# A change to a kernel

A Trainium2 kernel in raw Bass. Each change is traced through the code before it is run; then its result is given, and at the end why.

## The inputs

From the reference program:

~~~python
D_MODEL = 1024
BATCH = 1
SEQ = 256
DEPTH = 2
HEAD_DIM = 64
MLA_HEADS = 6
MLA_NOPE = 64
MLA_ROPE = 32
MLA_V = 64
MLA_Q_RANK = 256
MLA_KV_RANK = 128
ROPE_THETA = 10000.0
MLA_Q_BLOCK = 128
MOBA_HEADS = 6
MOBA_BLOCK = 256
MOBA_TOPK = 3
MOBA_Q_CHUNK = 32
DIL_PATTERNS = ((128, 1), (512, 4), (2048, 16))
DIL_GROUP_HEADS = 4
DIL_HEADS = DIL_GROUP_HEADS * len(DIL_PATTERNS)
N_ALIBI = DIL_HEADS + MOBA_HEADS
N_BRANCHES = 3
D_FF = 2816
NORM_EPS = 1e-6
NEG_INF = -1e30
MLA_IN = MLA_Q_RANK + MLA_KV_RANK + MLA_ROPE
MOBA_IN = 3 * MOBA_HEADS * HEAD_DIM
DIL_IN = 3 * DIL_HEADS * HEAD_DIM
GATE_IN = N_BRANCHES * D_MODEL
IN_COLS = MLA_IN + MOBA_IN + DIL_IN + GATE_IN
MLA_OUT = MLA_HEADS * MLA_V
MOBA_OUT = MOBA_HEADS * HEAD_DIM
DIL_OUT = DIL_GROUP_HEADS * HEAD_DIM
CHUNK = 64
Q_BLOCK = 128
LN_EPS = 1e-5
DEEPNORM_ALPHA = (2 * DEPTH) ** 0.25
DEEPNORM_BETA = (8 * DEPTH) ** -0.25
FFN_RES = 0.5
H_A = 8
HD_A = 64
ROT_A = HD_A // 4
ROPE_THETA_2 = 500000.0
H_B = 16
def setup_inputs(seed=0):
    out = dict(first_inputs(seed))
    for name, value in second_inputs(seed + 1).items():
        if name != "x":
            out[name + "_2"] = value
    return out
def setup_inputs(seed=0):
    import zlib
    import numpy as np
    out = dict(_drawn_inputs(seed))
    spreads = {}
    factors = {'ffn1_norm': 8.0,
     'mix_norm': 8.0,
     'q_norm': 8.0,
     'kv_norm': 8.0,
     'ffn2_norm': 8.0,
     'final_norm': 19.848,
     'gate_bias_2': 8.0,
     'diff_lambda_2': 6.29,
     'diff_subln_g_2': 33.563,
     'ssm_conv_b_2': 8.0,
     'ssm_A_log_2': 28.864,
     'ssm_D_2': 29.92,
     'ssm_norm_g_2': 26.24}
    for name, (base, spread) in spreads.items():
        noise = np.random.default_rng([zlib.crc32(name.encode()), seed]).standard_normal(out[name].shape)
        drawn = base * np.exp(spread * noise) if base else spread * noise
        out[name] = jnp.asarray(drawn.astype(out[name].dtype))
    for name, factor in factors.items():
        out[name] = (out[name] * factor).astype(out[name].dtype)
    return out
~~~

## The kernel

This version passes the check below. Parts that the changes do not touch are left out, as marked.

~~~python
import math
from collections import deque
from contextlib import ExitStack
import numpy as np
import concourse.bass as bass
from concourse import mybir
F32 = mybir.dt.float32
F32R = mybir.dt.float32r
ACT = mybir.ActivationFunctionType
ALU = mybir.AluOpType
AX_X = mybir.AxisListType.X
D = 1024
# ... lines 13 to 23 left out
def plan():
# ... lines 25 to 30 left out
    def ffn(key, l, gate, up, shift, down):
        for c in range(NCH):
            gemm((key, "up", l, c), (l,), 8,
                 [(gate, 256 * c, 256 * c + 256), (up, shift + 256 * c, shift + 256 * c + 256)])
        gemm((key, "down", l), (l,), 22, [(down, 0, 1024)])
# ... lines 36 to 66 left out
        for key, at in (("qa", QA), ("ka", KA), ("va", VA), ("qc", QC), ("kc", KC), ("vc", VC)):
# ... lines 68 to 83 left out
    out, at = [], 0
# ... lines 85 to 97 left out
    for i, (key, width, kts) in enumerate(plan()):
# ... lines 99 to 139 left out
class Signals:
# ... lines 141 to 146 left out
    def mark(self, kind, *key, by=1):
        self.n[kind] += by
        assert not self.sure or self.value[(kind, key)] == self.n[kind]
        self.value[(kind, key)] = self.n[kind]
        return self.sems[kind], by
    def at(self, kind, *key):
        return self.sems[kind], self.value[(kind, key)] if self.sure else 0
    def last(self, kind):
        return self.sems[kind], self.n[kind]
# ... lines 156 to 158 left out
    def wait_ge(self, sem, v):
        if self.seen.get(sem.name, 0) < v:
            self.seen[sem.name] = v
            self.e.wait_ge(sem, v)
class Counting:
    def step(self, *_, **__):
        return self
    wait_ge = then_inc = matmul = transpose = activation = preload_act_table_set = step
# ... lines 167 to 173 left out
    def put(self, buf, *events):
        self.free.append((buf, events))
class Halves:
    def __init__(self, name, hi, lo, nk):
        self.name, self.H, self.L, self.gen = name, hi, lo, 0
# ... lines 179 to 182 left out
        self.xt, self.H, self.L, self.nk, self.outs, self.free = xt, xt.H, xt.L, nk, outs, free
def memory(nc, ctx):
# ... lines 185 to 188 left out
    def halves(name, nk, scope=ctx):
# ... lines 190 to 204 left out
    def ffn(block):
        with ExitStack() as ph:
            halves("hT" + block, 22, ph)
            many("h" + block, 2, [128, 2, 256], F32, ph)
            sbuf("row" + block, [128, 256], F32, ph)
# ... lines 210 to 243 left out
    ffn("2")
    with ExitStack() as ph:
# ... lines 246 to 264 left out
        halves("oT2", 8, ph)
    return m
class Order:
    def __init__(self, m):
# ... lines 269 to 271 left out
        self.main, self.aux = Ring(m["ps"][0:4]), Ring(m["ps"][4:8])
        self.u, self.loaded, self.split, self.on_pool = 0, 0, [0, 0], set()
        self.lo_of, self.used_up = {}, {}
        self.fibers, self.chain = deque(), deque()
        self.stat_at = 0
        self.stage = -1
        self.x_free = [(("x0",),), (("x1",),)]
# ... lines 279 to 285 stand in the diff
        self.steps.append(step)
    def stat(self, n):
        if self.stat_at + n > 512:
            self.stat_at = 0
        a = self.m["stat"][:, self.stat_at:self.stat_at + n]
        self.stat_at += n
        return a
    def col(self, name, l, n, at=0):
# ... lines 294 to 304 left out
    def ahead(self):
        while self.loaded < len(self.blocks) and (self.loaded < NRAW or
                                                  self.blocks[self.loaded - NRAW][0][-1][0] in self.lo_of):
            self.load()
    def halve(self, part):
        i = self.split[part]
        b, off, n = self.where[i]
        raw = self.m["raw"][b % NRAW][:, off:off + n]
        hi, lo = self.m["whi"][i % NHL][:, 0:n], self.m["wlo"][i % NHL][:, 0:n]
        if part == 0:
            self.do("hi", i, b, hi, raw)
        else:
            self.lo_of[i] = ("lo_p" if i in self.on_pool else "lo", i)
            self.do(self.lo_of[i][0], i, lo, raw, hi)
        self.split[part] += 1
        self.ahead()
# ... lines 321 to 326 stand in the diff
        assert self.pieces[i][0] == key, (self.pieces[i][0], key)
        self.ahead()
        for part, upto in ((0, self.u + NHL), (1, self.u + NHL - 1)):
            while self.split[part] < min(len(self.pieces), upto):
                self.halve(part)
        assert self.split[1] > i
# ... lines 333 to 336 left out
    def background(self):
        while self.chain:
# ... lines 339 to 348 left out
    def drain(self):
        while self.fibers or self.chain:
            self.background()
    def spawn(self, fiber):
        next(fiber)
        self.fibers.append(fiber)
    def two(self):
        (a, f), (b, g) = self.main.get(), self.main.get()
        return [a, b], [f, g]
    def one(self):
        a, f = self.main.get()
        return [a], [f, f]
    def rows(self, i, t, job):
        self.do("rows", i, t, job, self.lo_of[i], [job.xt.ready[kt][t] for _, kt, _ in self.pieces[i][2]])
    def gemm(self, key, xt, nk, outs, free, mid=None, pre=None, post=None):
# ... lines 364 to 367 left out
        for _ in range(total - late):
            i = self.take(key)
            for t in (0, 1):
                self.rows(i, t, job)
                done[t] = ("mm", i, t)
            self.done()
        if late:
            for j in range(late):
# ... lines 376 to 378 left out
                self.rows(i, 0, job)
                done[0] = ("mm", i, 0)
            if post and key[0] not in ("f1", "f2", "o1"):
                self.relieve()
            mid(done[0])
            for j in range(late):
                if post and j == late - 1:
                    post()
                i = self.take(key)
                self.rows(i, 1, job)
# ... lines 389 to 391 left out
    def gemm_w(self, key, xt, nk, outs, free):
        job = Job(xt, nk, outs, free)
        seen = 0
        while seen < nk:
# ... lines 396 to 401 left out
    def to_T(self, src, after, nk, xt, gain=None):
        for k in range(0, nk, 2):
            n = min(2, nk - k)
            ps, free = self.aux.get()
            key = (xt.name, xt.gen, k)
            self.do("to_T", key, src, after, ps, free, xt, k, n, gain, xt.free)
# ... lines 408 to 410 left out
        xt.gen += 1
        return ("tr", *key)
    def turn(self, src, after, t, ks, xt, gain=None):
        for k in (ks, ks + 2):
            ps, free = self.aux.get()
            key = (xt.name, xt.gen, k, t)
            self.do("turn", key, src, after, ps, free, xt, k, t, gain, xt.free)
            for j in (0, 1):
                xt.ready[k + j][t] = ("xlo", *key)
            self.aux.put(ps, ("xlo", *key))
        return ("tr", *key)
    def mean_square(self, e, t, halves):
        r = self.stat(1)
# ... lines 424 to 467 stand in the diff
        self.do("vrow", i, self.vr_n[i], VROWS.index(name), self.vr_free[i])
        self.vr_n[i] += 1
        self.vr_free[i] = ()
# ... lines 471 to 477 stand in the diff
            self.vr_free[i] += (("xn", e, t, 1),)
            return self.turn_x(e, t)
# ... lines 480 to 506 stand in the diff
        hT, ring, row = m["hT" + block], Ring(m["h" + block]), m["row" + block]
        xt = m["xT"]
        def silu(c, t, h, h_free, bank, tok):
            self.do("silu", s, c, t, h, h_free, bank, tok, self.rstd[t])
            self.main.put(bank, ("gated", s, c, t))
# ... lines 512 to 518 left out
        def glu(c, h, h_free, banks, tok, scaled):
            for b in banks:
                self.main.put(b, ("gated", s, c, 0))
# ... lines 522 to 529 left out
        banks, free = self.two()
        h, h_free = ring.get()
        def mid(tok):
            silu(0, 0, h, h_free, banks[0], tok)
            self.between()
# ... lines 535 to 538 left out
        scaled = self.rstd[0] is not None
        for c in range(1, NCH):
            if c == 2:
                for _ in (0, 1):
                    self.main.free.append(self.aux.free.popleft())
# ... lines 544 to 548 left out
            if c == 1 and scaled:
                ps, ps_free = self.aux.get()
                self.do("scale_row", s, row, tuple(self.rstd), ps, ps_free, self.row_free)
# ... lines 552 to 554 left out
        xt.free = (tok,)
        (b01, n01), (b23, n23) = self.two(), self.two()
        for _ in (0, 1):
            self.aux.free.append(self.main.free.popleft())
# ... lines 559 to 603 stand in the diff
        return [b for b, _ in banks]
    def scores(self, key, ps, scale, bias, bias_there, nm, den, sms, slope=1.0):
        sm, sm_free = sms.get()
        self.do("scores", key, ps, sm, sm_free, scale, slope, bias, bias_there, nm)
# ... lines 608 to 626 left out
    def normed(self, key, view, den, n, ps, after):
        self.do("normed", key, view, den, n, ps, self.stat(2), after)
        self.aux.put(ps, ("copy_v", "o", *key))
        return ("copy_v", "o", *key)
    def mixer1(self, l, then):
        self.stage += 1
        m, xt = self.m, self.m["xT"]
# ... lines 634 to 638 left out
        nmd, dnd = self.stat(24), self.stat(24)
        def heads():
            items = [("mo", h) for h in range(6)] + [("di", h) for h in range(12)]
            probs, turned, banks = {}, {}, {}
            rows = [slice(0, 64), slice(64, 128)]
# ... lines 644 to 698 left out
        banks, free = self.two()
# ... lines 700 to 725 left out
        def mla_heads():
            ring = Ring(m["qkT"])
            turned, probs, pT = {}, {}, {}
# ... lines 729 to 788 left out
        xt.free = (toks[1],)
# ... lines 790 to 794 left out
        xt = self.m["xT"]
# ... lines 796 to 822 left out
    def mixer2(self, l, then):
        self.stage += 1
        m, xt = self.m, self.m["xT"]
# ... lines 826 to 844 left out
        tok = ("mm", i, 1)
# ... lines 846 to 923 left out
        def rope_chunk(name, n, base):
            banks, free = self.two()
            toks = self.gemm((name, l, n), xt, 8, [[(b, 0, 512)] for b in banks], free)
            def post():
# ... lines 928 to 1046 left out
        self.fibers.append(heads_c())
        gate = {}
        for c in range(6):
# ... lines 1050 to 1053 left out
            for t in (0, 1):
                self.do("gate2", l, c, t, G[:, t, 512 * c:512 * c + 512], banks[t],
                        row[:, 512 * (c % 2):512 * (c % 2) + 512], toks[t], there, fence3)
                self.main.put(banks[t], ("merge", "gate2", l, c, t))
            if c % 2:
                self.vr_free[i] = (("merge", "gate2", l, c, 0), ("merge", "gate2", l, c, 1))
            if c == 3:
                ob_there = self.to_T([ob[:, t, :] for t in (0, 1)], fence2[0:2], 8, oT, self.col("ssm_norm_g_2", l, 8))
        self.drain()
        xt.free = (toks[1],)
# ... lines 1064 to 1071 left out
        next(f)
        self.fibers.append(f)
        self.to_T([oa[:, t, :] for t in (0, 1)], (("vec", "oa", l, 7), ("vec", "gs", l)), 8, xt,
                  gsub.broadcast_to([128, 8]))
# ... lines 1076 to 1082 stand in the diff
        self.load()
        self.do("begin", 1)
# ... lines 1085 to 1091 stand in the diff
        for l in (0, 1):
            self.ffn("f1", l, self.enter_rms(3 * l + 1, self.col("mix_norm", l, 8)))
            self.mixer1(l, self.enter_scaled(3 * l + 2, self.col("ffn2_norm", l, 8)))
            if l == 0:
                self.ffn("f2", l, self.enter_scaled(3, self.col("ffn1_norm", 1, 8)))
        self.vr_free = [self.fence, self.fence]
        self.do("tables2", self.fence)
# ... lines 1099 to 1112 stand in the diff
def bc(ap, n):
    return ap.unsqueeze(2).broadcast_to([ap.shape[0], ap.shape[1], n])
def bc1(ap, n):
    return ap.unsqueeze(1).broadcast_to([ap.shape[0], n, ap.shape[1]])
def halves_of(ap):
    return [ap[:, 512 * n:512 * n + 512] for n in (0, 1)]
# ... lines 1119 to 1123 left out
def sync_program(engine, sg, m, steps, dram):
    sp, e, at, mark = Lane(engine), engine, sg.at, sg.mark
    blocks = place_pieces()
    offs = [0]
    for _, used in blocks:
        offs.append(offs[-1] + 128 * used)
    x, wpack, cols, rows, vrows, ident_d, bias_d, msk_d, rope_d, scratch, out = dram
    def begin(part):
        if part == 0:
            e.dma_start(m["ident"][:, :], ident_d).then_inc(*mark("id", by=16))
        e.dma_start(m["x"][part][:, :], x[0, 128 * part:128 * part + 128, :]).then_inc(*mark(f"x{part}", by=16))
        if part == 0:
            e.dma_start(m["cols"][:, :], cols).then_inc(*mark("col", by=16))
    def load(b, freed):
        for f in freed:
            sp.wait_ge(*at(*f))
        used = blocks[b][1]
        e.dma_start(m["raw"][b % NRAW][:, 0:used],
                    wpack[offs[b]:offs[b] + 128 * used].rearrange("(p c) -> p c", p=128)
                    ).then_inc(*mark(f"w{b % NRAW}", b, by=16))
    def tables1():
        e.dma_start(m["rope1"][:, :, :], rope_d[:, :, 0:64]).then_inc(*mark("rope1", by=16))
        e.dma_start(m["causal"][:, :], bias_d[4]).then_inc(*mark("causal", by=16))
        e.dma_start(m["dist"][:, :, :], bias_d[0:4].rearrange("n p c -> p n c")).then_inc(*mark("dist", by=16))
    def tables2(fence):
        sp.wait_ge(*at(*fence[0]))
        e.dma_start(m["strict"][:, :], bias_d[5]).then_inc(*mark("strict", by=16))
        e.dma_start(m["chunk"][:, :], bias_d[6]).then_inc(*mark("chunk", by=16))
        e.dma_start(m["rope2"][:, :, :], rope_d[:, :, 64:96]).then_inc(*mark("rope2", by=16))
    def vrow(i, n, row, freed):
        for f in freed:
            sp.wait_ge(*at(*f))
        e.dma_start(m["vr"][i][:, :], vrows[row:row + 1, :].broadcast_to([128, D])).then_inc(*mark(f"vr{i}", n, by=16))
    def rows_in(l, fence):
        sp.wait_ge(*at(*fence[0]))
        e.dma_start(m["rw"][:, :], rows[l:l + 1, :].broadcast_to([128, 272])).then_inc(*mark("rw", l, by=16))
        e.dma_start(m["decay"][0][:, 3, :], msk_d).then_inc(*mark("tri", l, by=16))
    def sums(l, q):
        e.dma_start(m["sums"][q % 2][:, :, :],
                    scratch[l, 4 * q:4 * q + 4, :].unsqueeze(0).broadcast_to([128, 4, 256])
                    ).then_inc(*mark(f"ar{q % 2}", l, q, by=16))
    def dt_sums(l, _):
        sp.wait_ge(*at("vec", "arow", l))
        e.dma_start(scratch[l], m["decay"][0][0:16, 2, 0:256]).then_inc(*mark("scr", l, by=16))
        sp.wait_ge(*at("scr", l))
        sums(l, 0)
        sums(l, 1)
    def decay_add(l, q):
# ... lines 1172 to 1184 stand in the diff
def tensor_program(engine, sg, m, steps, *_):
    pe, e, at, mark = Lane(engine), engine, sg.at, sg.mark
    pieces, ident = plan(), m["ident"]
    def rows(i, t, job, lo_there, ready):
        _, w, kts = pieces[i]
# ... lines 1190 to 1195 left out
        for j, (_, kt, _) in enumerate(kts):
            pe.wait_ge(*at(*ready[j]))
            for n, (xs, ws) in enumerate(((job.H, hi), (job.H, lo), (job.L, hi))):
                for bank, c0, c1 in job.outs[t]:
                    made = e.matmul(bank[:, 0:c1 - c0], xs[:, kt, sl], ws[:, j * w + c0:j * w + c1],
                                    start=kt == 0 and n == 0, stop=kt == job.nk - 1 and n == 2)
        made.then_inc(*mark("mm", i, t))
    def columns(i, job, lo_there, ready):
        _, w, kts = pieces[i]
# ... lines 1205 to 1210 left out
        for j, (_, kt, _) in enumerate(kts):
            for there in ready[j]:
                pe.wait_ge(*at(*there))
            for c, out in enumerate(job.outs):
                o = j * w + 128 * c
                for n, (ws, xs) in enumerate(((hi, job.H), (hi, job.L), (lo, job.H))):
                    made = e.matmul(out, ws[:, o:o + 128], xs[:, kt, :], start=kt == 0 and n == 0 and c % 2 == 0,
# ... lines 1218 to 1220 left out
        _, w, kts = pieces[i]
# ... lines 1222 to 1226 left out
        for _, kt, _ in kts:
# ... lines 1228 to 1244 left out
    def turn(key, src, after, ps, free, xt, k, t, *_):
        for f in (*free, *after):
            pe.wait_ge(*at(*f))
        for j in (0, 1):
            made = transpose(ps[:, 128 * j:128 * j + 128], src[:, 128 * (k + j):128 * (k + j) + 128])
        made.then_inc(*mark("tr", *key))
# ... lines 1251 to 1307 left out
        for _, free in banks:
            for f in free:
                pe.wait_ge(*at(*f))
        for (_, qT, kT), (ps, _) in zip(heads, banks):
            e.matmul(ps[:, 0:128], qT[:, 0:128], kT[:, 0:128], start=True, stop=True)
        for (key, qT, kT), (ps, _) in zip(heads, banks):
# ... lines 1314 to 1356 left out
def scalar_program(engine, sg, m, steps, *_):
    act, e, at, mark = Lane(engine), engine, sg.at, sg.mark
# ... lines 1359 to 1374 left out
    def turn(key, src, after, ps, free, xt, k, t, gain, xfree):
        act.wait_ge(*at("tr", *key))
        for f in xfree:
            act.wait_ge(*at(*f))
        sl = slice(128 * t, 128 * t + 128)
        if gain is None:
            made = e.activation(xt.H[:, k:k + 2, sl], ps[:, 0:256].rearrange("p (a b) -> p a b", a=2), ACT.Copy)
        else:
            for j in (0, 1):
                made = e.activation(xt.H[:, k + j, sl], ps[:, 128 * j:128 * j + 128], ACT.Copy,
                                    scale=gain[:, k + j:k + j + 1])
        made.then_inc(*mark("xhi", *key))
# ... lines 1387 to 1409 left out
    def mean_square(en, t, halves, xn_free, ss, ms, r):
        for f in xn_free:
            act.wait_ge(*at(*f))
        for n in (0, 1):
            act.wait_ge(*at(*halves[n]))
            made = e.activation(halves_of(m["xn"][:, t, :])[n], halves_of(m["x"][t])[n], ACT.Square,
                                accum_out=ss[:, n:n + 1])
        made.then_inc(*mark("sumsq", en, t))
    def silu(s, c, t, h, h_free, bank, tok, rstd):
# ... lines 1419 to 1423 left out
        else:
            act.wait_ge(*at(*rstd[1]))
# ... lines 1426 to 1447 left out
    def bank_out(there, out, bank, after):
        if there[0] == "copy_a":
            for f in after:
                act.wait_ge(*at(*f))
            e.activation(out, bank, ACT.Copy).then_inc(*mark(*there))
# ... lines 1453 to 1466 left out
    def dil_weights(l, nmd, dnd, lg, ls, *rest):
# ... lines 1468 to 1470 left out
        e.activation(lg, dnd, ACT.Ln).then_inc(*mark("act", "dil_ln", l))
# ... lines 1472 to 1477 left out
    def z_out(l, n, t, bank, tok, xn_free):
# ... lines 1479 to 1481 left out
        e.activation(halves_of(m["xn"][:, t, :])[n], bank[:, :], ACT.Silu).then_inc(*mark("gate", "z", l, n, t))
    def scalars(l, nlam, gsub, aneg, sd, es, fence):
        act.wait_ge(*at("vec", "lam_dot", l))
        e.activation(es, sd, ACT.Exp).then_inc(*mark("act", "lam_e", l))
        act.wait_ge(*at("col"))
# ... lines 1487 to 1528 left out
    def rope2(name, l, n, t, bank, tok, buf, free):
# ... lines 1530 to 1532 left out
        e.activation(buf[:, :], bank[:, :], ACT.Copy).then_inc(*mark("copy_a", "rope2", name, l, n, t))
# ... lines 1534 to 1571 left out
def vector_program(engine, sg, m, steps, *_):
    dve, e, at, mark, last = Lane(engine), engine, sg.at, sg.mark, sg.last
    sub, add, mul, amax, amin = ALU.subtract, ALU.add, ALU.mult, ALU.max, ALU.min
    def step(made):
        made.then_inc(*mark("vec", "step", sg.n["vec"]))
        dve.wait_ge(*last("vec"))
    def lo(i, out, raw, hi):
        dve.wait_ge(*at("hi", i))
        e.tensor_tensor(out, raw, hi.bitcast(F32), sub).then_inc(*mark("lo", i))
    def to_T(key, src, after, ps, free, xt, k, nk, gain, xfree):
        dve.wait_ge(*at("xhi", *key))
        if gain is None:
            hi = xt.H[:, k:k + nk, :].rearrange("p a b -> p (a b)")
            made = e.tensor_tensor(xt.L[:, k:k + nk, :].rearrange("p a b -> p (a b)"), ps[:, 0:256 * nk],
                                   hi.bitcast(F32), sub)
        else:
            for j in range(nk):
                made = e.scalar_tensor_tensor(out=xt.L[:, k + j, :], in0=ps[:, 256 * j:256 * j + 256],
                                              scalar=gain[:, k + j:k + j + 1], in1=xt.H[:, k + j, :].bitcast(F32),
                                              op0=mul, op1=sub)
        made.then_inc(*mark("xlo", *key))
    def turn(key, src, after, ps, free, xt, k, t, gain, xfree):
        dve.wait_ge(*at("xhi", *key))
        sl = slice(128 * t, 128 * t + 128)
        if gain is None:
            made = e.tensor_tensor(xt.L[:, k:k + 2, sl], ps[:, 0:256].rearrange("p (a b) -> p a b", a=2),
                                   xt.H[:, k:k + 2, sl].bitcast(F32), sub)
        else:
            for j in (0, 1):
                made = e.scalar_tensor_tensor(out=xt.L[:, k + j, sl], in0=ps[:, 128 * j:128 * j + 128],
                                              scalar=gain[:, k + j:k + j + 1], in1=xt.H[:, k + j, sl].bitcast(F32),
                                              op0=mul, op1=sub)
        made.then_inc(*mark("xlo", *key))
    def turn_h(s, c, h, ps, free, hT):
        dve.wait_ge(*at("xhi", "h", s, c))
        hi = hT.H[:, 2 * c:2 * c + 2, :].rearrange("p a b -> p (a b)")
        e.tensor_tensor(hT.L[:, 2 * c:2 * c + 2, :].rearrange("p a b -> p (a b)"), ps[:, :], hi.bitcast(F32), sub
                        ).then_inc(*mark("xlo", "h", s, c))
    def mean_square(en, t, halves, xn_free, ss, ms, r):
        dve.wait_ge(*at("sumsq", en, t))
        step(e.tensor_scalar(ms, ss[:, 0:1], ss[:, 1:2], 1.0 / D, add, mul))
        e.tensor_scalar(ms, ms, 1e-6, None, add).then_inc(*mark("msq", en, t))
    def rms(en, t, r):
        dve.wait_ge(*at("rstd", en, t))
        for n in (0, 1):
            e.tensor_scalar(halves_of(m["xn"][:, t, :])[n], halves_of(m["x"][t])[n], r, None, mul
                            ).then_inc(*mark("xn", en, t, n))
    def final(en, t, r, row, there):
        dve.wait_ge(*at("rstd", en, t))
        dve.wait_ge(*at(*there))
        for n in (0, 1):
# ... lines 1623 to 1646 stand in the diff
        e.tensor_scalar(m["x"][t][:, :], m["x"][t][:, :], ALPHA, None, mul).then_inc(*mark("vec", "alpha", en, t))
    def silu(s, c, t, h, h_free, bank, tok, rstd):
        dve.wait_ge(*at("silu", s, c, t))
        if rstd is None:
            made = e.tensor_tensor(h[:, t, :], h[:, t, :], bank[:, 256:512], mul)
        else:
            made = e.scalar_tensor_tensor(out=h[:, t, :], in0=bank[:, 256:512], scalar=rstd[0], in1=h[:, t, :],
                                          op0=mul, op1=mul)
        made.then_inc(*mark("gated", s, c, t))
    def scale_gate(s, c, h, h_free, bank, tok, row):
# ... lines 1657 to 1660 left out
        e.tensor_tensor(h[:, :, :], bank[:, :].rearrange("p (a b) -> p a b", a=2), bc1(row[:, :], 2), mul
# ... lines 1662 to 1666 left out
            e.tensor_tensor(h[:, :, :], h[:, :, :], bc1(row[:, :], 2), mul).then_inc(*mark("scaled", "h", s, c))
            dve.wait_ge(*at("scaled", "h", s, c))
        e.tensor_tensor(h[:, :, :], h[:, :, :], up, mul).then_inc(*mark("gated", s, c, 0))
    def halve_h(s, c, h, hT):
# ... lines 1671 to 1683 stand in the diff
        dve.wait_ge(*at(*bias_there))
        for f in sm_free:
            dve.wait_ge(*at(*f))
        e.scalar_tensor_tensor(out=sm[:, :], in0=ps[:, 0:384], scalar=scale / slope, in1=bias, op0=mul, op1=add
# ... lines 1688 to 1690 left out
        made = e.tensor_reduce(nm[:, 1:2], sm[:, 128:384], AX_X, amax, negate=True)
        if slope != 1.0:
            step(made)
            made = e.tensor_scalar(nm, nm, slope, None, mul)
        made.then_inc(*mark("nmax", *key))
    def normed(key, view, den, n, ps, r, after):
        dve.wait_ge(*at(*after))
        step(e.reciprocal(r, den))
# ... lines 1699 to 1706 left out
    def dil_weights(l, nmd, dnd, lg, ls, mx, tot, ex, w):
# ... lines 1708 to 1711 left out
        step(e.tensor_tensor(ls, lg, nmd, sub))
        step(e.tensor_reduce(v3(mx), v4h(ls), AX_X, amax))
        for g in range(3):
            made = e.tensor_tensor(v4(ls)[:, :, g, :], v4(ls)[:, :, g, :], v3(mx), sub)
        made.then_inc(*mark("vec", "dil_ls", l))
        dve.wait_ge(*at("act", "dil_e", l))
        step(e.tensor_reduce(v3(tot), v4h(ex), AX_X, add))
        for g in range(3):
            made = e.tensor_tensor(v4(ls)[:, :, g, :], v4(dnd)[:, :, g, :], v3(tot), mul)
        step(made)
        step(e.reciprocal(lg, ls))
        e.tensor_tensor(w, ex, lg, mul).then_inc(*mark("vec", "dil_w", l))
    def dil_sum(l, w):
# ... lines 1725 to 1733 left out
        e.tensor_tensor(o4, o4, o3[2], add).then_inc(*mark("vec", "dil_o", l))
    def rope(dst, src, t, h, products, sums):
# ... lines 1736 to 1743 left out
        e.tensor_tensor(dst[:, :, 16:32], a3[:, :, 16:32], b3[:, :, 0:16], add).then_inc(*mark(*sums))
    def latents(l, banks, toks, ss, ms, r, fence):
# ... lines 1746 to 1756 left out
        for t in (0, 1):
            dve.wait_ge(*at("rstd", "lat", l, t))
# ... lines 1759 to 1761 left out
    def bank_out(there, out, bank, after):
        if there[0] == "copy_v":
            for f in after:
                dve.wait_ge(*at(*f))
            e.tensor_copy(out, bank).then_inc(*mark(*there))
# ... lines 1767 to 1776 left out
    def merge(key, l, i, n, t, a, g, bank, tok, gate, plus, free):
# ... lines 1778 to 1787 left out
        if i == 2:
            dve.wait_ge(*at("merge", key, l, i, n, t))
            dve.wait_ge(*at("merge_p", key, l, n, t))
            e.tensor_tensor(a, a, g, add).then_inc(*mark("vec", "merged", key, l, n, t))
    def scalars(l, nlam, gsub, aneg, sd, es, fence):
# ... lines 1793 to 1797 left out
        e.tensor_reduce(sd, d3, AX_X, add).then_inc(*mark("vec", "lam_dot", l))
        lam_init = 0.8 - 0.6 * math.exp(-0.3 * l)
        dve.wait_ge(*at("act", "lam_e", l))
        e.tensor_scalar(nlam, es[:, 1:2], es[:, 0:1], -lam_init, sub, add).then_inc(*mark("vec", "nlam", l))
# ... lines 1802 to 1804 left out
        e.tensor_scalar(aneg[0:16, :], aneg[0:16, :], -1.0, None, mul).then_inc(*mark("vec", "an", l))
# ... lines 1806 to 1810 left out
    def dt_sums(l, aneg):
# ... lines 1812 to 1825 left out
        e.tensor_scalar(crow[:, 0, :], arow[:, 0:128], -1.0, None, mul).then_inc(*mark("vec", "crow0", l))
        e.tensor_scalar(crow[:, 4, :], arow[:, 128:256], -1.0, None, mul).then_inc(*mark("vec", "crow4", l))
# ... lines 1828 to 1834 left out
        e.tensor_scalar(crow[:, 3, :], crow[:, 2, :], tot[2], None, add).then_inc(*mark("vec", "crow", l))
# ... lines 1836 to 1838 left out
    def conv_rest(l, ct, src, acc, second):
        w = COLS[("ssm_conv_w_2", l)] + 4 * ct
        dve.wait_ge(*at("act", "conv_first", l, second))
# ... lines 1842 to 1871 left out
    def ssd_out(l, q, ps):
        dve.wait_ge(*at("att", "ssd", l, q))
        dve.wait_ge(*at("pool", "xd", l, 7, 1))
        for t in (0, 1):
            o = m["ob"][:, t, 256 * q:256 * q + 256]
            e.tensor_tensor(o, o, ps[:, 256 * t:256 * t + 256], add).then_inc(*mark("vec", "ssd_sum", l, q, t))
            dve.wait_ge(*at("vec", "ssd_sum", l, q, t))
            dve.wait_ge(*at("gate", "z", l, q // 2, t))
            e.tensor_tensor(o, o, m["xn"][:, t, 256 * q:256 * q + 256], mul).then_inc(*mark("vec", "ssd_y", l, q, t))
    def ssd_norm(l, t, ss, ms, r):
        dve.wait_ge(*at("sumsq", "ob", l, t))
        e.tensor_scalar(ms, ss, 1.0 / 512, 1e-5, mul, add).then_inc(*mark("msq", "ob", l, t))
        dve.wait_ge(*at("rstd", "ob", l, t))
# ... lines 1885 to 1889 left out
    def rope2(name, l, n, t, bank, tok, buf, free):
# ... lines 1891 to 1895 left out
        if rotated:
            dve.wait_ge(*at(*rotated.pop()))
# ... lines 1898 to 1901 left out
        e.tensor_tensor(d3[:, :, 8:16], a3[:, :, 8:16], b3[:, :, 0:8], add).then_inc(*mark("vec", "rot", name, l, n, t))
# ... lines 1903 to 1916 left out
    def oa_out(l, h, ps, ss, ms, r, jb, free):
        dve.wait_ge(*at("sumsq", "oa", l, h))
        e.tensor_scalar(ms, ss, 1.0 / 128, 1e-5, mul, add).then_inc(*mark("msq", "oa", l, h))
        dve.wait_ge(*at("rstd", "oa", l, h))
        e.tensor_tensor(m["oa"][:, :, 128 * h:128 * h + 128], ps[:, 0:256].rearrange("p (t d) -> p t d", t=2),
                        bc(r, 128), mul).then_inc(*mark("vec", "oa", l, h))
    def stick_scores(l, h, ps, z, z_free, w, w_free):
# ... lines 1924 to 1927 left out
        e.scalar_tensor_tensor(out=z[:, :], in0=ps[:, 0:384], scalar=0.125, in1=m["strict"][:, :], op0=mul, op1=add
                               ).then_inc(*mark("scores", "c", l, h))
    def stick(l, h, z, w):
        dve.wait_ge(*at("act", "soft", l, h))
        step(e.scalar_tensor_tensor(out=w[:, :], in0=z[:, :], scalar=0.0, in1=w[:, :], op0=amax, op1=add))
        dve.wait_ge(*at("vec", "zero"))
        for c, n in ((0, 128), (128, 256)):
            wv = w[:, c:c + n][:, ::-1]
            made = e.tensor_tensor_scan(wv, wv, m["zero"][:, 0:n], 0.0, add, add)
        step(made)
        e.tensor_tensor(z[:, :], z[:, :], w[:, :], sub).then_inc(*mark("vec", "stick", l, h))
    def gate2(l, c, t, g, bank, row, tok, there, fence):
# ... lines 1940 to 1942 left out
        e.tensor_tensor(g, bank[:, :], row, add).then_inc(*mark("merge", "gate2", l, c, t))
# ... lines 1944 to 1946 left out
    run(engine, steps, {
        "lo": lo, "to_T": to_T, "turn": turn, "turn_h": turn_h, "mean_square": mean_square, "rms": rms,
        "final": final, "layernorm": layernorm, "alpha": alpha, "silu": silu, "scale_gate": scale_gate, "glu": glu, "halve_h": halve_h, "add_x": add_x, "scores": scores,
# ... lines 1950 to 1955 left out
def gpsimd_program(engine, sg, m, steps, *_):
    pool, e, at, mark = Lane(engine), engine, sg.at, sg.mark
    def begin(part):
        if part == 0:
            e.memset(m["phalf"][:, :], -0.5).then_inc(*mark("half"))
    def root(r, var, *key):
        pool.wait_ge(*at("half"))
        pool.wait_ge(*at("msq", *key))
# ... lines 1964 to 1970 stand in the diff
            root(r[t], ms[:, 2 * t:2 * t + 2], "lat", l, t)
    def ssd_norm(l, t, ss, ms, r):
        root(r, ms, "ob", l, t)
    def oa_out(l, h, ps, ss, ms, r, jb, free):
# ... lines 1975 to 1978 left out
    def merge(key, l, i, n, t, a, g, *_):
        if i == 1:
            pool.wait_ge(*at("merge", key, l, 0, n, t))
            pool.wait_ge(*at("merge", key, l, 1, n, t))
            e.tensor_tensor(a, a, g, ALU.add).then_inc(*mark("merge_p", key, l, n, t))
# ... lines 1984 to 2000 left out
    run(engine, steps, {"begin": begin, "mean_square": mean_square, "layernorm": layernorm, "latents": latents,
                        "ssd_norm": ssd_norm, "oa_out": oa_out, "lo_p": lo_p, "merge": merge, "conv_out": conv_out,
                        "decay_cb": decay_cb})
def bass_two_blocks(nc: bass.Bass, *dram):
    with ExitStack() as ctx:
        m = memory(nc, ctx)
        sg = Signals({k: ctx.enter_context(nc.semaphore(f"s_{k}")) for k in
# ... lines 2008 to 2045 left out
def kernel(**inputs):
# ... lines 2047 to 2055 left out
    at = 0
# ... lines 2057 to 2074 left out
    rows = _np.concatenate([a["diff_lambda_2"].reshape(2, 256), a["ssm_D_2"]], axis=1)
# ... lines 2076 to 2085 left out
    scratch = nc.dram_tensor("scratch", (2, 16, 256), _mybir.dt.float32, kind="Internal").ap()
# ... lines 2087 to 2090 left out
~~~

## The check

Each version is built for the chip and then run in the instruction-level simulator with its race detector on. The run must end, and the outputs must be finite and agree with the reference within bounds. A version can fail by a data race, a semaphore race, a deadlock, NaN or inf, wrong values, a read of memory that it has not written, or a refusal by the build. The simulator fills memory that was never written with NaN and refuses most reads of bytes that still belong to an earlier tile.

## Change 1, to the kernel above

~~~diff
--- before.py
+++ after.py
@@ -279,7 +279,7 @@
         self.xn_free = ()
         self.rstd = [None, None]
         self.row_free = ()
-        self.later, self.second, self.early = [], None, False
+        self.later, self.second, self.early = [], [], 0
         self.fence = ()
         self.vr_at, self.vr_n, self.vr_free = 0, [0, 0], [(), ()]
     def do(self, *step):
@@ -321,6 +321,9 @@
     def relieve(self):
         self.on_pool |= {self.u + NHL - 1, self.u + NHL + 1, self.u + NHL + 2}
         if self.split[0] > self.split[1] == self.u + NHL - 1:
+            self.halve(1)
+    def catch_up(self):
+        if self.split[0] > self.split[1]:
             self.halve(1)
     def take(self, key, j=0):
         i = self.u + j
@@ -424,44 +427,44 @@
         self.do("mean_square", e, t, halves, self.xn_free, self.stat(2), self.stat(1), r)
         self.rstd[t] = (r, ("rstd", e, t))
     def enter_scaled(self, e, gain):
-        def f(t, halves):
+        def f(t, halves, _=None):
             self.mean_square(e, t, halves)
-            self.early = True
-            def turned():
-                xt = self.m["xT"]
-                for n in (0, 1):
-                    a = self.turn(self.m["x"][t][:, :], (halves[n], ("id",), ("col",)), t, 4 * n, xt, gain)
-                xt.gen += t
-                self.x_free[t] = (*halves, a)
-            return turned
+            self.early = 2
+            xt = self.m["xT"]
+            def turned(n):
+                a = self.turn(self.m["x"][t][:, :], (halves[n], ("id",), ("col",)), t, 4 * n, xt, gain)
+                if n:
+                    xt.gen += t
+                    self.x_free[t] = (*halves, a)
+            return [lambda: turned(0), lambda: turned(1)]
         return f
     def enter_rms(self, e, gain):
-        def f(t, halves):
+        def f(t, halves, _=None):
             self.mean_square(e, t, halves)
             self.do("rms", e, t, self.rstd[t][0])
             self.rstd[t] = None
             self.x_free[t] = (*halves, ("xn", e, t, 0), ("xn", e, t, 1))
-            self.early = False
-            def turned():
-                xt = self.m["xT"]
-                for n in (0, 1):
-                    b = self.turn(self.m["xn"][:, t, :], (("xn", e, t, n), ("id",), ("col",)), t, 4 * n, xt, gain)
-                xt.gen += t
-                self.xn_free = (b,)
-            return turned
+            self.early = 2
+            xt = self.m["xT"]
+            def turned(n):
+                b = self.turn(self.m["xn"][:, t, :], (("xn", e, t, n), ("id",), ("col",)), t, 4 * n, xt, gain)
+                if n:
+                    xt.gen += t
+                    self.xn_free = (b,)
+            return [lambda: turned(0), lambda: turned(1)]
         return f
     def turn_x(self, e, t):
-        self.early = False
-        def turned():
-            xt = self.m["xT"]
-            for n in (0, 1):
-                b = self.turn(self.m["x"][t][:, :], (("xn", e, t, n), ("id",)), t, 4 * n, xt)
-            xt.gen += t
-            def scale_x():
-                self.do("alpha", e, t, b)
-                self.x_free[t] = (("vec", "alpha", e, t),)
-            self.later.append(scale_x)
-        return turned
+        self.early = 1
+        xt = self.m["xT"]
+        def turned(n):
+            b = self.turn(self.m["x"][t][:, :], (("xn", e, t, n), ("id",)), t, 4 * n, xt)
+            if n:
+                xt.gen += t
+                def scale_x():
+                    self.do("alpha", e, t, b)
+                    self.x_free[t] = (("vec", "alpha", e, t),)
+                self.later.append(scale_x)
+        return [lambda: turned(0), lambda: turned(1)]
     def vrow(self, name):
         i = self.vr_at % 2
         self.vr_at += 1
@@ -471,7 +474,7 @@
         return self.m["vr"][i], i, (f"vr{i}", self.vr_n[i] - 1)
     def enter_final(self, e):
         row, i, there = self.vrow("final")
-        def f(t, halves):
+        def f(t, halves, _=None):
             self.mean_square(e, t, halves)
             self.do("final", e, t, self.rstd[t][0], row, there)
             self.rstd[t] = None
@@ -480,27 +483,28 @@
         return f
     def enter_ln(self, e, g, b):
         (lg, ig, tg), (lb, ib, tb) = self.vrow(g), self.vrow(b)
-        def f(t, halves):
-            self.do("layernorm", e, t, halves, self.stat(12), self.stat(2), self.stat(1), self.stat(1),
+        def f(t, halves, banks):
+            self.do("layernorm", e, t, halves, banks, self.stat(12), self.stat(2), self.stat(1), self.stat(1),
                     lg, tg, lb, tb)
             for i in (ig, ib):
                 self.vr_free[i] += (("xn", e, t, 1),)
+            for n in (0, 1):
+                self.main.put(banks[n], ("xn", e, t, n))
             self.x_free[t] = (("xn", e, t, 0), ("xn", e, t, 1))
             self.rstd[t] = None
             return self.turn_x(e, t)
         return f
     def between(self, *_):
-        if self.second:
-            self.second()
-        self.second = None
+        while self.second:
+            self.second.pop(0)()
     def between_early(self):
-        if self.early:
-            self.between()
+        for _ in range(self.early):
+            self.second.pop(0)()
     def run_later(self):
         for f in self.later:
             f()
         self.later = []
-    def ffn(self, key, l, then):
+    def ffn(self, key, l, then, in_psum=False):
         self.stage += 1
         s, m = self.stage, self.m
         block = "1" if s < 5 else "2"
@@ -559,45 +563,52 @@
         banks = [b01, b23]
         turned = []
         def update(t, tok):
-            self.do("add_x", s, t, (0, 1), banks[t], 0.5, tok, self.x_free[t])
-            for n in (0, 1):
-                self.main.put(banks[t][n], ("xnew", s, t, n))
-            return then(t, [("xnew", s, t, n) for n in (0, 1)])
+            self.do("add_x", s, t, (0, 1), banks[t], 0.5, tok, self.x_free[t], in_psum)
+            if not in_psum:
+                for n in (0, 1):
+                    self.main.put(banks[t][n], ("xnew", s, t, n))
+            return then(t, [("xnew", s, t, n) for n in (0, 1)], banks[t])
         def post():
-            if self.early:
-                turned.pop()()
+            for _ in range(self.early):
+                turned.pop(0)()
         toks = self.gemm((key, "down", l), hT, 22, [[(b, 512 * n, 512 * n + 512) for n, b in enumerate(bs)]
                                                     for bs in banks],
                          [(*n01[0], *n01[1]), (*n23[0], *n23[1])],
-                         lambda tok: turned.append(update(0, tok)), post=post)
+                         lambda tok: turned.extend(update(0, tok)), post=post)
         self.fence = (toks[1],)
-        if turned:
-            turned[0]()
+        for f in turned:
+            f()
+        self.catch_up()
         self.second = update(1, toks[1])
-    def product_out(self, key, l, then, half):
+    def product_out(self, key, l, then, half, in_psum=False):
         s = self.stage
         new = [[("xnew", s, t, n) for n in (0, 1)] for t in (0, 1)]
+        rows = [[], []]
         for n in (0, 1):
             banks, free = self.two()
             turned = []
             def update(t, tok):
-                self.do("add_x", s, t, (n,), [banks[t]], half, tok, self.x_free[t])
-                self.main.put(banks[t], ("xnew", s, t, n))
+                self.do("add_x", s, t, (n,), [banks[t]], half, tok, self.x_free[t], in_psum)
+                rows[t].append(banks[t])
+                if not in_psum:
+                    self.main.put(banks[t], ("xnew", s, t, n))
             def mid(tok):
                 update(0, tok)
-                turned.append(then(0, new[0]))
+                turned.extend(then(0, new[0], rows[0]))
             def post():
-                if self.early:
-                    turned.pop()()
+                for _ in range(self.early):
+                    turned.pop(0)()
             toks = self.gemm((key, l, n), self.m["xT"], 8, [[(b, 0, 512)] for b in banks], free, mid if n else None,
                              post=post)
             self.fence = (toks[1],)
             if n == 0:
                 update(0, toks[0])
-            elif turned:
-                turned[0]()
+            else:
+                for f in turned:
+                    f()
+                self.catch_up()
             update(1, toks[1])
-        self.second = then(1, new[1])
+        self.second = then(1, new[1], rows[1])
     def qk(self, heads, after):
         banks = [self.aux.get() for _ in heads]
         self.do("qk", heads, after, banks)
@@ -1076,7 +1087,7 @@
         third = lambda: self.to_T([oc[:, t, :] for t in (0, 1)], (("copy_v", "o", "c", l, 15),), 8, oT)
         self.branches("br2", l, [(1, 8), (0, 8), (2, 8)], [oT, xt, oT], G, gate, [ob[:, t, :] for t in (0, 1)],
                       (ob_there,), third, 0.0)
-        self.product_out("o2", l, then(), 1.0)
+        self.product_out("o2", l, then(), 1.0, True)
     def build(self):
         m = self.m
         self.do("begin", 0)
@@ -1085,7 +1096,8 @@
         self.ahead()
         self.do("tables1")
         enter = self.enter_scaled(0, self.col("ffn1_norm", 0, 8))
-        enter(0, [("x0",)] * 2)()
+        for f in enter(0, [("x0",)] * 2):
+            f()
         for part in (0, 1):
             self.halve(part)
         self.second = enter(1, [("x1",)] * 2)
@@ -1099,14 +1111,14 @@
         self.ffn("f2", 1, self.enter_final(6))
         for l in (0, 1):
             e = 7 + 3 * l
-            self.ffn("F1", l, self.enter_ln(e, (l, "ln1_g"), (l, "ln1_b")))
+            self.ffn("F1", l, self.enter_ln(e, (l, "ln1_g"), (l, "ln1_b")), True)
             self.mixer2(l, lambda: self.enter_ln(e + 1, (l, "ln2_g"), (l, "ln2_b")))
             last = self.enter_ln(e + 2, (l, "ln3_g"), (l, "ln3_b"))
-            def store(t, halves):
-                last(t, halves)
-                return lambda: self.do("store", t)
-            self.ffn("F2", l, store if l else last)
-        self.second()
+            def store(t, halves, banks):
+                last(t, halves, banks)
+                return [lambda: self.do("store", t, 0), lambda: self.do("store", t, 1)]
+            self.ffn("F2", l, store if l else last, True)
+        self.between()
         self.do("end")
         assert self.u == len(self.pieces)
         return self.steps
@@ -1172,13 +1184,12 @@
         if q < 2:
             sp.wait_ge(*at("vec", "decay_add", l, q))
             sums(l, q + 2)
-    def store(t):
-        sp.wait_ge(*at("xn", 12, t, 0))
-        sp.wait_ge(*at("xn", 12, t, 1))
-        e.dma_start(out[0, 128 * t:128 * t + 128, :], m["x"][t][:, :]).then_inc(*mark("out", t, by=16))
+    def store(t, n):
+        sp.wait_ge(*at("xn", 12, t, n))
+        e.dma_start(out[0, 128 * t:128 * t + 128, 512 * n:512 * n + 512], halves_of(m["x"][t])[n]
+                    ).then_inc(*mark("out", t, n, by=16))
     def end():
-        sp.wait_ge(*at("out", 1))
-        sp.wait_ge(*at("out", 0))
+        sp.wait_ge(*at("out", 1, 1))
         sp.wait_ge(*at("scr", 1))
     run(engine, steps, {"begin": begin, "load": load, "tables1": tables1, "tables2": tables2, "vrow": vrow,
                         "rows_in": rows_in, "dt_sums": dt_sums, "decay_add": decay_add, "store": store, "end": end})
@@ -1623,24 +1634,22 @@
             xs = halves_of(m["x"][t])[n]
             e.scalar_tensor_tensor(out=xs, in0=xs, scalar=r, in1=halves_of(row)[n], op0=mul, op1=mul
                                    ).then_inc(*mark("xn", en, t, n))
-    def layernorm(en, t, halves, st, mv, ve, r, lg, tg, lb, tb):
-        xs = halves_of(m["x"][t])
+    def layernorm(en, t, halves, banks, st, mv, ve, r, lg, tg, lb, tb):
         for n in (0, 1):
             dve.wait_ge(*at(*halves[n]))
-            made = e.bn_stats(st[:, 6 * n:6 * n + 6], xs[n])
+            made = e.bn_stats(st[:, 6 * n:6 * n + 6], banks[n][:, :])
         step(made)
         step(e.bn_aggr(mv, st))
         e.tensor_scalar(ve, mv[:, 1:2], 1e-5, None, add).then_inc(*mark("msq", en, t))
         dve.wait_ge(*at(*tg))
-        for n in (0, 1):
-            made = e.scalar_tensor_tensor(out=xs[n], in0=xs[n], scalar=mv[:, 0:1], in1=halves_of(lg)[n],
-                                          op0=sub, op1=mul)
-        step(made)
-        dve.wait_ge(*at("rstd", en, t))
         dve.wait_ge(*at(*tb))
         for n in (0, 1):
-            e.scalar_tensor_tensor(out=xs[n], in0=xs[n], scalar=r, in1=halves_of(lb)[n], op0=mul, op1=add
-                                   ).then_inc(*mark("xn", en, t, n))
+            e.scalar_tensor_tensor(out=banks[n][:, :], in0=banks[n][:, :], scalar=mv[:, 0:1], in1=halves_of(lg)[n],
+                                   op0=sub, op1=mul).then_inc(*mark("vec", "centred", en, t, n))
+            dve.wait_ge(*at("rstd", en, t))
+            dve.wait_ge(*at("vec", "centred", en, t, n))
+            e.scalar_tensor_tensor(out=halves_of(m["x"][t])[n], in0=banks[n][:, :], scalar=r, in1=halves_of(lb)[n],
+                                   op0=mul, op1=add).then_inc(*mark("xn", en, t, n))
     def alpha(en, t, turned):
         dve.wait_ge(*at("xn", en, t, 1))
         dve.wait_ge(*at(*turned))
@@ -1671,13 +1680,14 @@
         dve.wait_ge(*at("xhi", "h", s, c))
         e.tensor_tensor(hT.L[:, 2 * c:2 * c + 2, :], h[:, :, :], hT.H[:, 2 * c:2 * c + 2, :].bitcast(F32), sub
                         ).then_inc(*mark("xlo", "h", s, c))
-    def add_x(s, t, ns, banks, half, tok, x_free):
+    def add_x(s, t, ns, banks, half, tok, x_free, in_psum):
         dve.wait_ge(*at(*tok))
         for f in x_free:
             dve.wait_ge(*at(*f))
         for n, bank in zip(ns, banks):
             xs = halves_of(m["x"][t])[n]
-            e.scalar_tensor_tensor(out=xs, in0=bank[:, :], scalar=half, in1=xs, op0=mul, op1=add
+            e.scalar_tensor_tensor(out=bank[:, :] if in_psum else xs, in0=bank[:, :], scalar=half, in1=xs, op0=mul,
+                                   op1=add
                                    ).then_inc(*mark("xnew", s, t, n))
     def scores(key, ps, sm, sm_free, scale, slope, bias, bias_there, nm):
         dve.wait_ge(*at("att", "s", *key))
@@ -1964,7 +1974,7 @@
         e.tensor_tensor(r, var, m["phalf"][:, 0:var.shape[-1]], ALU.pow).then_inc(*mark("rstd", *key))
     def mean_square(en, t, halves, xn_free, ss, ms, r):
         root(r, ms, en, t)
-    def layernorm(en, t, halves, st, mv, ve, r, *_):
+    def layernorm(en, t, halves, banks, st, mv, ve, r, *_):
         root(r, ve, en, t)
     def latents(l, banks, toks, ss, ms, r, fence):
         for t in (0, 1):
~~~

### Trace

1. Diff inventory, in order.
   - `Order.__init__`: `second` becomes a list, `early` a count.
   - `catch_up` is new: one extra `halve(1)`.
   - `enter_scaled`, `enter_rms`, `turn_x`: each returns two half-turns (k 0..3, then k 4..7). `early` is 2, 2 and 1.
   - `enter_final`: takes an ignored third argument.
   - `enter_ln`: receives `banks` and puts them back into `main` with tokens `("xn", e, t, n)`.
   - `between`, `between_early`: pop from the list.
   - `ffn`, `product_out`: `in_psum` defers bank puts; `catch_up` follows the gemm.
   - `mixer2`, `build`: pass True for o2, F1 and F2; the store splits in two.
   - `store`, `end`: four DMAs on `out`, one wait.
   - `layernorm`: statistics and centring in PSUM, result into `m["x"]`.
   - `add_x`: output may be the bank. The Pool `layernorm` signature gains `banks`.

2. List lengths. Does `post` pop an empty list? In `ffn`, `mid` runs `turned.extend(update(0, tok))`, giving two entries, before `post` pops 2 or 1; the rest run in `for f in turned`. In `product_out` at n=0, `mid` is None, `turned` is empty, yet `post` is passed and `early` may now be nonzero. The gemm calls `mid(done[0])` unconditionally under `if late:`, and `post` sits in that same branch. A None `mid` therefore requires late = 0, so `post` never runs at n=0. Closed.

3. Does `between_early` overdraw `second`? `second` is set by `update(1, ...)`, `then(1, ...)` or `enter(1, ...)`. Each gives two entries and sets `early` at the same time, so one call is in bounds. Its call sites are left out, so a second call on an empty list cannot be excluded from the print, nor is one shown. `enter_final` returns `self.turn_x(e, t)`, also a list.

4. Turn keys. For t=0: (gen,0,0),(gen,2,0) at n=0, then k 4 and 6 at n=1, and gen += 0. For t=1: k 0,2,4,6, and gen += 1 only at n=1. All are distinct, and `xt.ready[k + j][t]` changes only for that t.

5. An early `turn_x` in o2 writes xT while the o2 gemm still reads xT. The turn for t=0 writes columns 0:128; the remaining rows read columns 128:256. Reads of 0:128 precede the transposes on PE, and ACT does `act.wait_ge(*at("tr", *key))`. The Trainium skill's tensor engine page says matmuls start and complete in program order, so `tr` implies those reads ended. DVE writes L only after `xhi`. The t=1 early half in the next stage is covered likewise. The PE source read of x half n waits `("xn", e, t, n)`, and k 4n..4n+3 covers exactly that half.

6. `alpha` waits `xn` half 1 and `b`. `b` comes from n=1, the later PE transposes, so both halves have been read. `xn_free` and the scaled `x_free` are likewise set at n=1, before the next mean square or add. For t=0 all turns finish before `update(1)`.

7. `catch_up`: can lo(i) overwrite a live wlo slot? It fires only where `split[0] > split[1]`, so hi(i) is already in the step list, and `lo` waits `at("hi", i)`. `take` issues hi only up to u+NHL-1, whose slot predecessor is piece u-1, already multiplied in list order. The waits in `hi` and `lo_p` are left out, but lo is issued no further ahead than hi. `halve` then calls `ahead`, whose loads wait on lo events emitted earlier in the list.

8. Bank supply. F1 down: main holds 4 plus the 2 borrowed from aux, 6 in all. Two `two()` calls take 4, and two go back to aux. t=0 banks return in `update(0)` through `f`, t=1 banks in `update(1)`; the Python points match the old ones. o2: n=0 takes 2 and keeps them, n=1 takes 2 more, so 4 are needed at entry. `product_out` restores what it takes, and F2 afterwards must have 6 = 4 + 2 in main for its down gemm, so o2 enters with 4. `rows[0]` holds two banks when `mid` calls `then`, and `rows[1]` holds two when `then(1, ...)` runs. No empty ring.

9. `add_x` in PSUM: out is the bank in fp32, in0 the bank, in1 SBUF x. That is one PSUM tensor input and a 4-byte write, both legal on VectorE. It waits `mm` and `x_free` (alpha), so x is the scaled value. PE meanwhile writes other banks. Later matmuls open with `start=True`, so DVE data left in a bank cannot be added to.

10. `layernorm` run for t=0. Wait xnew 0, bn_stats bank 0; wait xnew 1, bn_stats bank 1; `step` waits for it; bn_aggr with `step`; ve marks `msq`. Pool computes r and marks `rstd`. DVE waits tg and tb. For n=0: centre in place and mark `centred`; wait rstd; wait that `centred`; write x half 0 and mark `xn` 0. n=1 repeats. Is the bank overwritten while statistics read it? `step` closed that. Is mv ready? bn_aggr was stepped. Is x half n still being read by `add_x`? Both `xnew` waits passed. The algebra is (y - mean)*g*r + b, as before. No bank is read as a second PSUM operand: lg and lb are SBUF.

11. Is waiting tb earlier a cycle? The SP `vrow` step precedes the ffn or o2 steps and waits only on `vr_free` events of earlier steps. Each added wait points to an earlier step or, for rstd, to Pool's half of the same step, which needs only `msq`, marked before DVE waits. No cycle appears. `vr_free` uses `xn` 1, later on DVE than every read of lg and lb by that t.

12. Bank reuse waits `("xn", e, t, n)`, the last DVE read of bank n, so the next matmul cannot collide with DVE there.

13. Stores. Order is (0,0),(0,1),(1,0),(1,1): `post` pops one, the loop runs the next, and `between` runs the last two. `out` values are 16, 32, 48, 64. Does dropping the other wait lose a store? `at("out", 1, 1)` is 64, the sum of all four full increments, so it cannot be met until all have landed. No intermediate value is waited on. Event names match: en = 10 + 2 = 12. Each half waits its own `xn`.

14. Signatures: DVE `layernorm` and Pool `layernorm` both gain `banks` in fourth place, and `add_x` gains `in_psum` last. Every caller of `then` passes three arguments, and `enter` in `build` passes two to an `f` with a default.

15. Weighing: no printed line yields a fault. The riskiest new access is the in-place centring in a PSUM bank that returns to `main`; `self.main.put(banks[n], ("xn", e, t, n))` together with the `centred` wait closes it. What remains is the unseen call sites of `between_early`. The forecast is that the version passes.

Verdict before the run: it passes the check (chance of passing: 86 in 100).

### Result

The version passed the check. It also gave the right result on a Trainium2 chip.

## Why change 1 passed

A near version failed with a semaphore race:

~~~text
SemaphoreRace: SP (I-2472) waits for semaphore $149 s_out >= 16, which can be met by SP (I-2463) (incremented it to 16) and also by SP (I-2469) (incremented it to 64): on hardware the wait may pass after either.
~~~

From that version to this one:

~~~diff
--- before.py
+++ after.py
@@ -1190,7 +1190,5 @@
                     ).then_inc(*mark("out", t, n, by=16))
     def end():
-        for t in (0, 1):
-            for n in (0, 1):
-                sp.wait_ge(*at("out", t, n))
+        sp.wait_ge(*at("out", 1, 1))
         sp.wait_ge(*at("scr", 1))
     run(engine, steps, {"begin": begin, "load": load, "tables1": tables1, "tables2": tables2, "vrow": vrow,
~~~

The easiest place to break is the end of the program. The output now leaves in four DMAs, all counted on one semaphore: `store(t, n)` marks `("out", t, n)` by 16 each, so the recorded values are 16, 32, 48 and 64.

The near version waited for each in turn. Its message names I-2472 waiting for `s_out >= 16`, which I-2463 meets by bringing the count to 16. I-2469, which brings it to 64, can meet it too. I-2472 is likely the first wait of the removed loop, and the two increments likely the first and the fourth store.

The rule behind the message is that, where a wait counts DMA increments, an increment which it does not count must be ordered after the wait or after the increments that the wait counts. The Trainium skill's DMA page gives the chip side: DMAs in flight finish their engine shares independently. With a shared semaphore, an intermediate count does not say which of them landed.

This version keeps only `sp.wait_ge(*at("out", 1, 1))`. Its value is 64, the sum of all four full increments, so every byte has landed when it passes, in whatever order the stores finish. No wait for 16, 32 or 48 on `s_out` remains.

The larger rewrite, centring inside PSUM banks, holds by `self.main.put(banks[n], ("xn", e, t, n))` and the `centred` wait before the final read.

The trace in hindsight. The forecast was right, and step 13 decided it: 64 as the sum of four increments, with no intermediate wait.
Step 9, "Later matmuls open with `start=True`", is too wide: `columns` sets start only with `c % 2 == 0`, and how its outputs share banks is left out.
Step 11, "needs only `msq`", is false: `root` also waits `at("half")`, marked once in `begin`. Its "Each added wait points to an earlier step" or to Pool is false too: the new `centred` wait points to a DVE instruction of the same step, issued before it, so it makes no cycle.
Step 14, "Every caller of `then` passes three arguments", is false: `mixer2` calls `then()` with none, since there it is the lambda that builds the function.
Steps 2, 3, 7 and 8 rested partly on left-out lines: the gemm's `late`, the calls of `between_early`, the waits in `hi`, and ring counts. The pass settles those doubts for the checker, and the correct chip result agrees.

To carry over. When one output DMA is split into several on a shared semaphore, check that each wait on it is for the full sum of their increments, or that every increment which the wait does not count is ordered after the wait or after the increments that it counts.
